# A change to a kernel

A Trainium2 kernel in raw Bass. Each change is traced through the code before it is run; then its result is given, and at the end why.

## The inputs

From the reference program:

~~~python
D_MODEL = 1024
BATCH = 1
SEQ = 256
DEPTH = 2
DEC_BATCH = 1
DEC_SEQ = 64
PAST_LEN = 128
CHUNK = 64
Q_BLOCK = 128
HEAD_DIM = 64
MIX_WIDTH = D_MODEL
H_MEM = 4
MEM_WIDTH = H_MEM * HEAD_DIM
SELF_WIDTH = MIX_WIDTH - MEM_WIDTH
H_A = SELF_WIDTH // (2 * HEAD_DIM)
H_B = SELF_WIDTH // HEAD_DIM
N_MEM = 256
N_BUCKETS = 32
REL_MAX_DIST = 128
D_FF = ((8 * D_MODEL // 3 + 127) // 128) * 128
N_A = DEPTH // 2
N_B = DEPTH - N_A
EPS = 1e-6
NEG_INF = -1e30
SCALE = HEAD_DIM ** -0.5
kernel_name = 'yoco_diff_fox_streaming_step'
~~~

The reference program's inputs, by name, type and shape:

~~~text
x_prompt: float32 [1, 256, 1024]
x_sample: float32 [1, 64, 1024]
mem_prompt: float32 [1, 256, 1024]
cache_a_k: float32 [1, 1, 128, 6, 2, 64]
cache_a_v: float32 [1, 1, 128, 6, 128]
cache_b_k: float32 [1, 128, 12, 64]
cache_b_v: float32 [1, 128, 12, 64]
cache_b_logf: float32 [1, 128, 12]
cache_mem_k: float32 [2, 1, 256, 4, 64]
cache_mem_v: float32 [2, 1, 256, 4, 64]
rel_table: float32 [32, 6]
g_ffn1: float32 [2, 1024]
w_ffn1_in: float32 [2, 1024, 5632]
w_ffn1_out: float32 [2, 2816, 1024]
g_attn: float32 [2, 1024]
g_ffn2: float32 [2, 1024]
w_ffn2_in: float32 [2, 1024, 5632]
w_ffn2_out: float32 [2, 2816, 1024]
w_out: float32 [2, 1024, 1024]
g_mem: float32 [2, 1024]
w_mkv: float32 [2, 1024, 512]
g_qm: float32 [2, 64]
g_km: float32 [2, 64]
w_in_a: float32 [1, 1024, 2560]
g_qa: float32 [1, 64]
g_ka: float32 [1, 64]
lam_q1: float32 [1, 64]
lam_k1: float32 [1, 64]
lam_q2: float32 [1, 64]
lam_k2: float32 [1, 64]
g_sub: float32 [1, 128]
w_in_b: float32 [1, 1024, 1024]
g_qb: float32 [1, 64]
g_kv: float32 [1024]
w_kv: float32 [1024, 1548]
b_f: float32 [12]
g_kb: float32 [64]
~~~

## The kernel

This version passes the check below. Parts that the changes do not touch are left out, as marked.

~~~python
import math
from contextlib import ExitStack
import concourse.bass as bass
import numpy as np
from concourse import mybir
F32 = mybir.dt.float32
F32R = mybir.dt.float32r
ALU = mybir.AluOpType
ACT = mybir.ActivationFunctionType
AX = mybir.AxisListType
P = 128
D = 1024
KD = D // P
D_FF = 2816
KF = D_FF // P
ROWS_P, ROWS_S, PAST, N_MEM = 256, 64, 128, 256
R = ROWS_P + ROWS_S
HD = 64
H_A, H_B, H_MEM = 6, 12, 4
N_BUCKETS = 32
EPS = 1e-6
SCALE = HD ** -0.5
NEG = -1e30
LAM_INIT = 0.8 - 0.6 * math.exp(-0.3 * 0)
BLK = KD * 256
BLK_OUT = (KF // 2) * P
NREL = ROWS_P + P - 1
GAIN = {n: KD * i for i, n in enumerate(
    ["mem0", "mem1", "ffn1_0", "attn_0", "ffn2_0", "kv", "ffn1_1", "attn_1", "ffn2_1"])}
HGAIN = {n: 9 * KD + i for i, n in enumerate(
    ["qa", "ka", "qm0", "qm1", "km0", "km1", "qb", "kb", "sub"])}
NGAIN = 9 * KD + 9
STAGES = [("in0", 11, 44, KD), ("mkv0", 1, 4, KD), ("mkv1", 1, 4, KD), ("out0", 8, 8, 0), ("pa", 5, 20, KD), ("wo0", 2, 8, 0),
          ("in1", 11, 44, KD), ("out1", 8, 8, 0), ("kv", 3, 12, KD),
          ("in2", 11, 44, KD), ("out2", 8, 8, 0), ("pb", 2, 8, KD), ("wo1", 2, 8, 0),
          ("in3", 11, 44, KD), ("out3", 8, 8, 0)]
PAIR0, TILE0, XN0 = {}, {}, {}
_n = _t = _x = 0
for _name, _pairs, _tiles, _xs in STAGES:
    PAIR0[_name], TILE0[_name], XN0[_name] = _n, _t, _x
    _n, _t, _x = _n + _pairs, _t + _tiles, _x + _xs
NEXT = {a[0]: b[0] for a, b in zip(STAGES, STAGES[1:])}
KIND = {"mkv": BLK, "in": BLK, "out": BLK_OUT, "pa": BLK, "pb": BLK, "wo": BLK, "kv": BLK}
def block_size(stage):
    return KIND[stage.rstrip("0123456789")]
NORM = {"in0": 0, "mkv0": 1, "pa": 2, "in1": 3, "kv": 4, "pb": 5, "in3": 6}
HNORM = {"mkv0": (0, 2, 0), "mkv1": (1, 2, 2), "pa_k": (2, 6, 4), "pa_q": (3, 6, 10), "pa_m": (4, 2, 16),
         "sub": (5, 6, 18), "kv": (6, 6, 24), "pb_m": (7, 2, 30), "pb_q": (8, 6, 32)}
IN_MS = ("pa_q", "pb_m")
HEAD_FREE = {"mkv0": 0, "mkv1": 1, "pa_k": 2, "pa_q": 2, "pa_m": 3, "sub": 5, "kv": 6, "pb_m": 7, "pb_q": 7}
AUX0 = {"mkv0": 0}
AUX0["mkv1"] = AUX0["mkv0"] + 2 + 2
AUX0["pa_k"] = AUX0["mkv1"] + 2 + 2
AUX0["pa_q"] = AUX0["pa_k"] + 6
AUX0["pa_v"] = AUX0["pa_q"] + 4
AUX0["pa_q4"] = AUX0["pa_v"] + 5
AUX0["pa_m"] = AUX0["pa_q4"] + 2
AUX0["kv"] = AUX0["pa_m"] + 2
AUX0["dec"] = AUX0["kv"] + 1 + 6 + 1 + 6
AUX0["pb_m"] = AUX0["dec"] + 2
WF = KD * HD + HD
def offsets(sizes):
    at, table = 0, {}
    for name, n in sizes:
        table[name] = (at, n)
        at += n
    return table, at
EARLY_AT, EARLY = offsets([("gain", NGAIN), ("ones_d", 1), ("eps", 1), ("ident", P)])
SELECT_AT, SELECT = offsets([("selq", 14 + P), ("selo", 15 + P), ("spread", 8 * P)])
LATE_AT, LATE = offsets([("causal", 256), ("zero", 1), ("bf", H_B), ("clf", H_B)])
CHUNKED = [(0, 0, 0, 0, 64), (1, 0, 64, 128, 128), (2, 0, 192, 256, 192), (3, 1, 0, 512, 256), (4, 1, 256, 768, 192)]
SQUARE = [(0, 0, 0, 0, 128), (1, 0, 128, 128, 256), (0, 1, 0, 384, 128), (1, 1, 128, 512, 256), (2, 1, 384, 768, 192)]
SHARE = 96
def attention_units(layer):
    heads, memory = [], []
    for t in range(6):
        if layer == 0:
            heads.append(dict(kind="diff", tile=t, q=[t] * 5, segs=SQUARE,
                              turn=[(0, 0, 0), (128, 0, 128), (256, 0, 256), (768, 1, 384), (896, 1, 448)]))
            continue
        heads.append(dict(kind="fox", tile=t, q=[t] * 5, segs=CHUNKED,
                          turn=[(0, 0, 0), (128, 0, 128), (256, 0, 256), (384, 1, 0),
# ... lines 83 to 94 stand in the diff
LAST = len(START) - 1
HALF_AT = {3: 0, 4: 1}
ROW_BANK = [4, 5, 2, 3, 4, 5]
STORED = {"in1": 16 * 6, "in2": 16 * 7}
UNITS = [attention_units(0), attention_units(1)]
NU = len(UNITS[0])
EW = 1024
DEC = 832
DEC_HI = 640
def encoder_kernel(nc, a):
    ctx = ExitStack()
    with ctx:
        def sb(name, shape, dt=F32, where=ctx):
            return where.enter_context(nc.sbuf_tensor(name, shape, dt))
        def sem(name):
            return ctx.enter_context(nc.semaphore(name))
        raw = [sb(f"raw{s}", [P, BLK]) for s in range(2)]
        whi = [sb(f"whi{s}", [P, BLK], F32R) for s in range(2)]
        wlo = [sb(f"wlo{s}", [P, BLK], F32R) for s in range(2)]
        x = sb("x", [P, KD, R])
        with ExitStack() as region:
            ew12 = sb("ew12", [P, 2, EW], F32, region)
            sb("between", [P, EW], F32, region)
        xhi = sb("xhi", [P, KD, R], F32R)
        xlo = sb("xlo", [P, KD, R], F32R)
        with ExitStack() as region:
            hhi = sb("hhi", [P, KF, R], F32R, region)
            hlo = sb("hlo", [P, KF, R], F32R, region)
        with ExitStack() as region:
            wfs = sb("wfs", [P, WF], F32R, region)
        with ExitStack() as region:
            sb("below", [P, 14 * R], F32, region)
            dec = sb("dec", [P, DEC], F32R, region)
        qk = sb("qk", [P, 14, R])
        vT = sb("vT", [P, 6, R])
        mixhi = sb("mixhi", [P, KD, R], F32R)
        mixlo = sb("mixlo", [P, KD, R], F32R)
        with ExitStack() as region:
            sb("beneath", [P, 8 * R], F32, region)
            memt = sb("memt", [P, KD, N_MEM], F32, region)
        sb("under", [P, 8 * R])
        bias_s = sb("bias_s", [P, H_A, 192])
        dgq = sb("dgq", [P, 2, 4, P])
        minus = sb("minus", [P, P])
        sb("above", [P, 8 * R - H_A * 192 - 9 * P])
        rt0, rt1, rt2 = sb("rt0", [P, R]), sb("rt1", [P, R]), sb("rt2", [P, R])
        with ExitStack() as region:
            turns = sb("turns", [P, DEC + DEC_HI], F32R, region)
        with ExitStack() as region:
            gate = sb("gate", [P, 2, R], F32, region)
            silu = sb("silu", [P, 2, R], F32, region)
            up = sb("up", [P, 2, R], F32, region)
            hid = sb("hid", [P, 2, R], F32, region)
            lz = sb("lz", [P, 3, H_B], F32, region)
            lt = sb("lt", [P, 6, 3, H_B], F32, region)
            sq = sb("sq", [P, 2, R], F32, region)
            wf = sb("wf", [P, WF], F32, region)
        pt = sb("pt", [P, 2, EW])
        ew0 = sb("ew0", [P, EW])
        dg = sb("dg", [P, 2, HD])
        sb("beyond", [P, 2, 4, HD])
        idd = sb("idd", [P, HD])
        hsq = sb("hsq", [P, R])
        ew = [ew0[:], ew12[:, 0], ew12[:, 1]]
# ... lines 159 to 186 left out
        early = sb("early", [P, EARLY])
        select = sb("select", [P, SELECT], F32R)
        late = sb("late", [P, LATE])
        gsub = sb("gsub", [P, 1])
        lam = sb("lam", [P, 4])
        nb = sb("nb", [P, 2, 5])
        sm = sb("sm", [P, 2, 5])
        rc = sb("rc", [P, 2, 5])
        lf = sb("lf", [P, 3, H_B])
        lf8 = sb("lf8", [P, 4, H_B])
        lf8_hi = sb("lf8_hi", [P, 3 * H_B + P], F32R)
        lf8_lo = sb("lf8_lo", [P, 3 * H_B + P], F32R)
        zT = qk[0:H_B, 13, :]
        scratch = nc.dram_tensor("bias_scratch", [64, H_A, NREL + 1], F32, kind="Internal").ap()
        pairs = [ctx.enter_context(nc.psum_tensor(f"pair{i}", [P, 1024], F32)) for i in range(2)]
        banks = [pairs[i // 2][:, 512 * (i % 2):512 * (i % 2) + 512] for i in range(4)]
        banks += [ctx.enter_context(nc.psum_tensor(f"bank{i}", [P, 512], F32)) for i in (4, 5)]
        aux = [banks[4], banks[5]]
        OB = ctx.enter_context(nc.psum_tensor("outs", [P, 1024], F32))
        MS, HS = OB[:, 0:512], OB[:, 512:1024]
        def part(array, offsets, name):
            o, n = offsets[name]
            return array[:, o:o + n]
        ident, gain, ones_d, epsc = (part(early, EARLY_AT, n) for n in ("ident", "gain", "ones_d", "eps"))
        selq, selo, spread = (part(select, SELECT_AT, n) for n in ("selq", "selo", "spread"))
        causal, zero, bfb, clf = (part(late, LATE_AT, n) for n in ("causal", "zero", "bf", "clf"))
        def out_tile_of(t):
            return qk[:, t if t < 6 else t + 6, :]
        def tile_a(j):
            return qk[:, 6 + j, :] if j < 6 else qk[:, j - 6, :] if j < 12 else vT[:, j - 12, :] if j < 18 else qk[:, j - 6, :]
        def tile_b(j):
            return qk[:, 6 + j, :] if j < 2 else qk[:, j - 2, :]
        def pair_of(column):
            return spread[:, column * P:(column + 1) * P]
        landed = [sem(f"landed{s}") for s in range(2)]
        hi_ready = [sem(f"hi_ready{s}") for s in range(2)]
        lo_ready = [sem(f"lo_ready{s}") for s in range(2)]
        half_used = sem("half_used")
        acc_ready = sem("acc_ready")
        acc_free = sem("acc_free")
        xn_hi = sem("xn_hi")
        xn_lo = sem("xn_lo")
        sq_ready = sem("sq_ready")
        ssum_step = sem("ssum_step")
        ms_ready = sem("ms_ready")
        root = sem("root")
        r_ready = sem("r_ready")
        hsq_ready = sem("hsq_ready")
        hsq_raw = sem("hsq_raw")
        hlo_ready = sem("hlo_ready")
        hstat = sem("hstat")
        hr_ready = sem("hr_ready")
        aux_ready = sem("aux_ready")
        aux_free = sem("aux_free")
        silu_out = sem("silu_out")
        hid_ready = sem("hid_ready")
        hh_ready = sem("hh_ready")
        hl_ready = sem("hl_ready")
        s_ready = sem("s_ready")
        s_taken = sem("s_taken")
        exp_done = sem("exp_done")
        rc_ready = sem("rc_ready")
        w_ready = sem("w_ready")
        w_first = sem("w_first")
# ... lines 251 to 256 stand in the diff
        o_taken = sem("o_taken")
        mix_hi = sem("mix_hi")
        mix_lo = sem("mix_lo")
        sub_row = sem("sub_row")
        sub_scaled = sem("sub_scaled")
        sub_hi = sem("sub_hi")
        sub_lo = sem("sub_lo")
        sub_rest = sem("sub_rest")
        zeroed = sem("zeroed")
        d_turns = sem("d_turns")
        dec_hi = sem("dec_hi")
        lf_step = sem("lf_step")
        lf_act = sem("lf_act")
        lf_ready = sem("lf_ready")
        wf_hi_ready = sem("wf_hi_ready")
        wf_lo_ready = sem("wf_lo_ready")
        lam_sum = sem("lam_sum")
        lam_exp = sem("lam_exp")
        trel_ready = sem("trel_ready")
        bias_in = sem("bias_in")
        dve_chain = sem("dve_chain")
        d_mem = sem("d_mem")
        d_piece = [sem(f"d_piece{q}") for q in range(LAST)]
        d_piece1 = [sem(f"d_piece1{q}") for q in range(LAST)]
        piece1_hi = sem("piece1_hi")
        ones_there = sem("ones_there")
        d_third = sem("d_third")
        first_half = sem("first_half")
        third_hi = sem("third_hi")
        third_lo = sem("third_lo")
        piece1_lo = sem("piece1_lo")
        piece_hi = sem("piece_hi")
        wo_half = sem("wo_half")
        kv_half = sem("kv_half")
        mkv_half = sem("mkv_half")
        hs_ready = sem("hs_ready")
        hs_free = sem("hs_free")
        wo_half_lo = sem("wo_half_lo")
        piece_lo = sem("piece_lo")
        d_early = sem("d_early")
        d_x = [sem(f"d_x{q}") for q in range(LAST + 1)]
        d_const = sem("d_const")
        d_cache_a = sem("d_cache_a")
        d_cache_b = sem("d_cache_b")
        d_scratch = sem("d_scratch")
        d_bias = sem("d_bias")
        d_out = sem("d_out")
        const_loads = [(select, a["select"]), (late, a["late"]), (hot, a["hot"]), (table, a["table"]),
                       (lamv, a["lamv"])]
        CONST = 16 * len(const_loads)
        weights = {"mkv0": a["w_mkv"][0:2], "mkv1": a["w_mkv"][2:4], "pa": a["w_in_a"], "pb": a["w_in_b"],
                   "kv": a["w_kv"], "wo0": a["w_out"][0:4], "wo1": a["w_out"][4:8],
                   "in0": a["w_ffn1_in"][0:22], "in1": a["w_ffn2_in"][0:22],
                   "in2": a["w_ffn1_in"][22:44], "in3": a["w_ffn2_in"][22:44],
                   "out0": a["w_ffn1_out"][0:16], "out1": a["w_ffn2_out"][0:16],
                   "out2": a["w_ffn1_out"][16:32], "out3": a["w_ffn2_out"][16:32]}
        block = ctx.enter_context(nc.Block())
        @block.sync
        def _(sp):
            def load_pair(stage, i, n):
                size = block_size(stage)
                for s in range(2):
                    if not isinstance(n, int) or n >= 1:
# ... lines 320 to 402 left out
        def _(pe):
# ... lines 404 to 439 left out
            def head_broadcast(hn, f0, w, tiles=None):
                idx, s_n, _ = HNORM[hn]
# ... lines 442 to 446 left out
            def turn_slot(f, src, blocks):
                wait_aux(f)
                for v, lo, n, at in blocks:
                    last = nc.tensor.transpose(aux[f % 2][0:n, at:at + P], src[:, v, lo:lo + n], ident[:])
                last.then_inc(aux_ready, 1)
            def turn_values(f0, src, tiles, chunks):
                f = f0
                for lo, n in chunks:
                    for v0 in range(0, tiles, 4):
                        turn_slot(f, src, [(v, lo, n, (v - v0) * P) for v in range(v0, min(v0 + 4, tiles))])
# ... lines 457 to 575 left out
                                           slot == 0, slot == 1, each)
                            last.then_inc(acc_ready if slot else half_used, 1)
                        if after:
                            after(2 * i + q)
                body(0, True)
                if after:
                    for i in range(1, 4):
                        body(i, False)
                else:
                    with pe.Fori(1, 4) as i:
                        body(i, False)
            def attention(layer):
                units, u0 = UNITS[layer], NU * layer
                def scores(i):
                    if i >= len(units):
                        return
                    unit, u = units[i], u0 + i
                    pair = banks[2 * (i % 2):2 * (i % 2) + 2]
                    if unit["kind"] == "diff":
                        square_scores(unit["tile"], pair, i, u)
                        return
                    last_of = {seg[1]: n for n, seg in enumerate(unit["segs"])}
                    for n, (c, b, at, _, keys) in enumerate(unit["segs"]):
                        first = n == 0 or unit["segs"][n - 1][1] != b
                        qt = unit["q"][n]
                        fox = unit["kind"] == "fox"
                        if first and i >= 2 and not fox:
                            pe.wait_ge(s_taken, 2 * (u - 2) + b + 1)
                        if fox and n == 0:
                            pe.wait_ge(s_taken, 2 * (u - 2) + 2)
                            for bank, lo, w in ((0, 0, 384), (1, 384, 448)):
                                mm(pair[bank][:, 0:w], pair_of(unit["tile"]), dec[:, lo:lo + w], start=True, stop=False)
                        t = unit["tile"]
                        for h in range(2):
                            own = slice(HD * h, HD * h + HD)
                            q = qk[own, qt if layer else qt + 6, 64 * c:64 * c + 64]
                            if fox:
                                keyed = [(kbT[own, t, 0:keys], 0)] if c < 4 else [
                                    (ckT[own, t, :], 0), (kbT[own, t, ROWS_P:R], PAST)]
                            elif unit["kind"] == "mem":
                                keyed = [(kmT[own, layer, t - 6, :], 0)]
                            else:
                                keyed = [(cmk[own, qt - 6, :], 0)]
                            for k, to in keyed:
                                last = mm(pair[b][own, at + to:at + to + k.shape[-1]], q, k, start=not fox,
                                          stop=not fox or last_of[b] == n and to == keyed[-1][1])
                        if last_of[b] == n:
                            last.then_inc(s_ready, 1)
                def square_scores(t, pair, i, u):
                    if i >= 2:
                        pe.wait_ge(s_taken, 2 * (u - 2) + 2)
                    own = [slice(0, HD), slice(HD, P)]
                    for at, rows, keys in ((0, slice(0, P), P), (P, slice(P, 2 * P), 2 * P)):
                        for h in range(2):
                            mm(pair[h][:, at:at + keys], qk[own[h], t, rows], qk[own[h], 6 + t, 0:keys],
                               start=True, stop=True)
                    sample = slice(ROWS_P, R)
                    for b, at, keyed in ((0, 384, lambda o: ckT[o, t, 0:SHARE]), (1, 384, lambda o: ckT[o, t, SHARE:PAST]),
                                         (1, 384 + PAST - SHARE, lambda o: qk[o, 6 + t, sample])):
                        for o in own:
                            k = keyed(o)
                            last = mm(pair[b][o, at:at + k.shape[-1]], qk[o, t, sample], k, start=True, stop=True)
                        if at != 384 or b == 0:
                            last.then_inc(s_ready, 1)
# ... lines 640 to 645 stand in the diff
                            if diff:
                                pe.wait_ge(w_ready, 2 * u + 1)
                            else:
                                pe.wait_ge(w_first, u - 5)
                            if layer == 0 or i >= 3:
                                pe.wait_ge(pads_clear, 3 * layer + min(i + 1 - 3 * layer, 3))
                            pe.wait_ge(aux_free, aux_by[layer][i])
# ... lines 653 to 659 stand in the diff
                            last = mm(aux[to // 256][:, to % 256:to % 256 + HD], rows, dg[:, u % 2, :],
                                      start=True, stop=True)
                        elif diff:
                            out, qt = aux[to // 256][:, to % 256:to % 256 + P], min(n, 1)
                            mm(out, rows, dgq[:, u % 2, qt, :], start=True, stop=False)
                            if n == 0:
                                pe.wait_ge(w_ready, 2 * u + 2)
                            last = mm(out, ew[u % 3][:, 384 + at:384 + at + P], dgq[:, u % 2, 2 + qt, :],
# ... lines 668 to 679 stand in the diff
                    two = [slice(0, HD), slice(HD, P)]
                    def weights_of(lo, n, h):
                        return w[:, lo:lo + n * P].rearrange("p (c e r) -> p c e r", c=n, e=2)[:, :, h, :]
# ... lines 683 to 693 stand in the diff
                                          start=c == 0, stop=c == 1)
# ... lines 695 to 700 stand in the diff
                                          start=start, stop=stop)
                    else:
                        q = HD
                        mm(OB[:, 0:4 * q], vrow[:, 0, own], w[:, 0:4 * q], start=True, stop=False)
                        mm(OB[:, 2 * q:4 * q], vrow[:, 1, own], w[:, 4 * q:6 * q], start=False, stop=True)
                        mm(OB[:, 4 * q:5 * q], cv[:, own], w[:, 6 * q:7 * q], start=True, stop=False)
                        last = mm(OB[:, 4 * q:5 * q], vrow[:, 2, own], w[:, 7 * q:8 * q], start=False, stop=True)
                    last.then_inc(av_done, 1)
                def sub_rows(tiles):
                    for t in tiles:
                        if t == 0:
                            pe.wait_ge(hr_ready, HNORM["sub"][0] + 1)
                            pe.wait_ge(s_taken, 18)
                        if t >= 4:
                            pe.wait_ge(sub_scaled, t - 3)
                        mm(banks[ROW_BANK[t]][:, 0:R], spread[:, HD * t:HD * t + 1].broadcast_to([P, P]),
                           rs[:, 0:R], start=True, stop=True).then_inc(sub_row, 1)
                def between():
                    pe.wait_ge(pt_first, u0 + step[0] + 1)
                    pe.wait_ge(pt_second, u0 + step[0] + 1)
                step = [0]
                def run_heads_first():
                    pe.wait_ge(acc_free, TILE0["pa"] + 20)
                    scores(1)
                    for i in range(len(units)):
                        step[0] = i
                        turns_of(i)
                        scores(i + 2)
                        if i == 0:
                            between()
                            head_broadcast("pa_q", AUX0["pa_q4"] + 1, R, [5])
                        if i in (2, 3):
                            between()
                            head_broadcast("pa_m", AUX0["pa_m"] + i - 2, R, [i - 2])
                        if i == 7:
                            head_stat("sub", 5, R)
                        values(i)
                        if i == 8:
                            sub_rows(range(4))
                        if i == 0:
                            head_stat("pa_m", 0, R)
                            head_stat("pa_m", 1, R)
                        if i == 2:
                            head_stat("sub", 0, R)
                        if 2 <= i <= 5:
                            head_stat("sub", i - 1, R)
                def query_row(j):
                    pe.wait_ge(hr_ready, HNORM["pb_q"][0] + 1)
                    if j:
                        pe.wait_ge(hs_free, j)
                    mm(HS[:, 0:R], pair_of(j), rs[:, 0:R], start=True, stop=True).then_inc(hs_ready, 1)
                def run_memory_first():
                    turns_of(0)
                    pe.wait_ge(acc_free, TILE0["pb"] + 8)
                    scores(1)
                    head_stat("pb_q", 4, R)
                    head_stat("pb_q", 5, R)
                    values(0)
                    scores(2)
                    turns_of(1)
                    query_row(0)
                    values(1)
                    pe.wait_ge(hs_free, 1)
                    query_row(1)
# ... lines 765 to 849 left out
            V_CHUNKS = [(0, P), (P, P), (256, 64)]
            pe.wait_ge(ones_there, 1)
            for _ in range(15):
# ... lines 853 to 882 left out
            scores_b, attention_b, _ = attention(1)
# ... lines 884 to 922 left out
            def tail_kv(i, j):
                f = AUX0["kv"] + 1
                if i == 1 and j < 3:
                    if j == 0:
                        pe.wait_ge(acc_free, TILE0["kv"] + 12)
                    lo, n = V_CHUNKS[j]
                    turn_slot(f + 2 * j, vT, [(v, lo, n, v * P) for v in range(4)])
                    turn_slot(f + 2 * j + 1, vT, [(v, lo, n, (v - 4) * P) for v in (4, 5)])
                if i == 1 and j == 3:
                    f += 6
                    wait_aux(f)
                    for c, lo in enumerate((0, 128, 192)):
                        last = nc.tensor.transpose(aux[f % 2][:, 16 * c:16 * c + H_B], zT[:, lo:lo + P],
# ... lines 936 to 977 left out
        def _(act):
# ... lines 979 to 988 left out
            def split_half(stage, q):
                slot, half = q // 2, slice(q % 2 * BLK // 2, (q % 2 + 1) * BLK // 2)
# ... lines 991 to 993 left out
                nc.scalar.activation(whi[slot][:, half], raw[slot][:, half], ACT.Copy
# ... lines 995 to 1068 left out
                        act.wait_ge(hid_ready, m0 + 2 * i + c + 1)
                        settle()
                        nc.scalar.activation(hhi[:, bass.ds(2 * i + c, 1), :], hid[:, c:c + 1, :], ACT.Copy
                                             ).then_inc(hh_ready, 1)
                if after:
                    for i in range(4):
                        body(i, None)
                        after(i)
                with act.Fori(4 if after else 0, 10) as i:
                    body(i, None)
                body(10, block_size(NEXT[stage]))
            def ffn_out(stage, gname, xn, after=None):
                n0, t0 = PAIR0[stage], TILE0[stage]
                def body(i, size):
                    for q in range(2):
                        d = 2 * i + q
                        nsz = size if (size is not None and q == 1) else BLK_OUT
                        if nsz:
                            split_hi(0, n0 + d + 1, nsz, half_used, hu0[stage] + d + 1)
                        last = isinstance(i, int) and d == 7
                        if nsz and not last:
                            split_hi(1, n0 + d + 1, nsz, acc_ready, t0 + d + 1)
                        if xn:
                            act.wait_ge(ssum_step, KD * NORM[xn] + d - 1)
                            act.wait_ge(acc_free, t0 + d + 1)
                            settle()
                            nc.scalar.activation(xhi[:, bass.ds(d, 1), :], x[:, bass.ds(d, 1), :],
                                                 ACT.Identity, scale=gain[:, bass.ds(GAIN[gname] + d, 1)]
                                                 ).then_inc(xn_hi, 1)
                            nc.scalar.activation(sq[:, q, :], x[:, bass.ds(d, 1), :].rearrange("p o r -> p (o r)"),
                                                 ACT.Square).then_inc(sq_ready, 1)
                        if nsz and last:
                            split_hi(1, n0 + d + 1, nsz, acc_ready, t0 + d + 1)
                if after:
                    for i in range(3):
                        body(i, None)
                        after(2 * i + 1)
                else:
                    with act.Fori(0, 3) as i:
                        body(i, None)
                body(3, block_size(NEXT[stage]) if stage in NEXT else 0)
            def mix_out(stage, layer, gname, xn):
                n0, t0 = PAIR0[stage], TILE0[stage]
                for j in range(8):
                    pair, slot, col = j // 4, (j // 2) % 2, j % 2
                    if j == 0:
                        split_hi(0, n0 + 1, BLK, acc_ready, t0 + 2)
                    act.wait_ge(acc_free, t0 + j + 1)
                    input_hi(x[:, j, :], xhi[:, j, :], gname, j)
                    stream_square(NORM[xn], j, x[:, j, :], R)
                    if col == 1 and j > 1:
                        split_hi(slot, n0 + pair + 1, BLK, acc_ready, t0 + j + 1)
            def attention(layer):
                units, u0 = UNITS[layer], NU * layer
                def exps(i, bank):
                    if i >= len(units):
                        return
                    unit, u = units[i], u0 + i
                    act.wait_ge(s_taken, 2 * u + bank + 1)
                    for n, (_, b, _, at, keys) in enumerate(unit["segs"]):
                        if b == bank:
                            v = ew[u % 3][:, at:at + keys]
                            last = nc.scalar.activation(v, v, ACT.Exp, bias=nb[:, u % 2, n:n + 1], scale=-1.0,
                                                        accum_out=sm[:, u % 2, n:n + 1])
# ... lines 1133 to 1139 stand in the diff
                    nc.scalar.activation(pt[:, u % 2, 0:w], aux[0][:, 0:w], ACT.Copy).then_inc(pt_first, 1)
                def out_hi(i):
                    unit, u = units[i], u0 + i
                    t = unit["tile"]
                    act.wait_ge(o_taken, u + 1)
                    if unit["kind"] == "diff":
                        head_square("sub", t, out_tile_of(t), R)
                    elif unit["kind"] == "mem_s":
                        nc.scalar.activation(mixhi[:, 6:8, ROWS_P:R], qk[:, 12:14, ROWS_P:R], ACT.Copy
                                             ).then_inc(mix_hi, 1)
                    else:
                        w = R if unit["kind"] == "fox" else ROWS_P
                        nc.scalar.activation(mixhi[:, t, 0:w], out_tile_of(t)[:, 0:w], ACT.Copy
                                             ).then_inc(mix_hi, 1)
                def sub_tiles_hi(tiles):
                    for t in tiles:
                        act.wait_ge(sub_scaled, t + 1)
                        nc.scalar.activation(mixhi[:, t, :], out_tile_of(t), ACT.Copy).then_inc(sub_hi, 1)
                def first_exps():
                    exps(0, 0)
                    exps(0, 1)
                def out_copy(i):
                    unit, u = units[i], u0 + i
                    act.wait_ge(av_done, u + 1)
                    if unit["kind"] == "mem_s":
                        dst, o = qk[:, 12:14, ROWS_P:R], OB[:, 0:P].rearrange("p (c r) -> p c r", c=2)
                    else:
                        w = R if unit["kind"] == "fox" else ROWS_P
                        dst, o = out_tile_of(unit["tile"])[:, 0:w], OB[:, 0:w]
                    nc.scalar.activation(dst, o, ACT.Copy).then_inc(o_taken, 1)
# ... lines 1170 to 1175 stand in the diff
                    for i in range(len(units)):
                        if i < 7:
                            exps(i + 1, 1)
                        copy_first(i)
                        if i == 7:
                            exps(8, 1)
                            head_root("sub", R)
                        if 1 <= i < 7:
                            out_hi(i - 1)
                        if i == 1:
                            head_root("pa_m", R)
                        exps(i + 2, 0)
                        if i in HALF_AT:
                            split_half("wo0", HALF_AT[i])
                        if i == 8:
                            copy_rest(8)
                    out_hi(6)
                    out_hi(7)
                    split_half("wo0", 2)
                    out_hi(8)
                    sub_tiles_hi(range(6))
                    split_half("wo0", 3)
                def run_memory_first():
                    copy_first(0)
                    exps(1, 0)
                    exps(1, 1)
                    head_root("pb_q", R)
                    copy_first(1)
                    copy_rest(1)
                    out_hi(0)
                    exps(2, 0)
                    exps(2, 1)
                    out_copy(1)
                    out_hi(1)
                    exps(3, 0)
                    exps(3, 1)
                    copy_first(2)
                    copy_rest(2)
                    exps(4, 0)
                    out_copy(2)
                    out_hi(2)
                    for i in range(3, len(units)):
                        if i < 7:
                            exps(i + 1, 1)
                        if i >= 4:
                            out_copy(i - 1)
                        copy_first(i)
                        if i == 7:
                            exps(8, 1)
                        if i >= 4:
                            out_hi(i - 1)
                        if 4 <= i < 6:
                            split_half("wo1", i - 4)
                        exps(i + 2, 0)
                        if i == 7:
                            split_half("wo1", 2)
                            split_half("wo1", 3)
                    out_hi(len(units) - 1)
                return first_exps, run_memory_first if layer else run_heads_first
            hu0 = {"out0": 0, "out1": 8, "out2": 16, "out3": 24}
            act.dma_start(early[:], a["early"]).then_inc(d_early, 16)
            act.dma_start(raw[1][:, 0:256], weights["in0"][1][:, 0:256]).then_inc(d_piece1[0], 16)
            nc.scalar.preload_act_table_set("natural_log_exp_and_others")
            act.wait_ge(d_early, 16)
# ... lines 1240 to 1315 left out
            def decays_hi(j):
# ... lines 1317 to 1319 left out
                for q, (lo, w) in enumerate(((0, 384), (384, 448))):
                    f = AUX0["dec"] + q
                    act.wait_ge(aux_ready, f + 1)
                    nc.scalar.activation(dec[0:H_B, lo:lo + w], aux[f % 2][0:H_B, 0:w], ACT.Copy
# ... lines 1324 to 1331 left out
        def _(dve):
# ... lines 1333 to 1344 left out
            def split_half(stage, q):
                slot, half = q // 2, slice(q % 2 * BLK // 2, (q % 2 + 1) * BLK // 2)
# ... lines 1347 to 1351 left out
                tt(wlo[slot][:, half], raw[slot][:, half], f32(whi[slot][:, half]), ALU.subtract
# ... lines 1353 to 1361 left out
            def row_norm(stage, w):
                v, half = newton(MS[:, 0:w], P, w, (rt0, rt1, rt2))
                stt(out=r[:, 0:w], in0=v, scalar=-3.0, in1=half, op0=ALU.add, op1=ALU.mult).then_inc(r_ready, 1)
                dve.wait_ge(r_ready, NORM[stage] + 1)
            def head_root(hn, w, tmp=(rt0, rt1, rt2)):
                src = MS if hn in IN_MS else HS
                v, half = newton(src[0:64, 0:w], 64, w, tmp)
                val = tmp[0]
                stt(out=val[0:64, 0:w], in0=v, scalar=-3.0, in1=half, op0=ALU.add, op1=ALU.mult)
                link(stt(out=rs[0:64, 0:w], in0=v, scalar=-3.0, in1=half, op0=ALU.add, op1=ALU.mult))
# ... lines 1372 to 1380 left out
            def take_values(f0, tiles, chunks, dst):
                f = f0
                for c, (_, n) in enumerate(chunks):
# ... lines 1384 to 1394 left out
            def input_lo(src, at, k, w, lo=xlo, hi=xhi):
                stt(out=lo[:, k, 0:w], in0=src, scalar=gain[:, at:at + 1], in1=f32(hi[:, k, 0:w]),
                    op0=ALU.mult, op1=ALU.subtract).then_inc(xn_lo, 1)
            def inputs_lo(stage, gname, src, w, lo=xlo, hi=xhi, tiles=range(KD)):
                for k in tiles:
                    dve.wait_ge(xn_hi, XN0[stage] + k + 1)
                    input_lo(src(k), GAIN[gname] + k, k, w, lo, hi)
# ... lines 1402 to 1508 left out
            def attention(layer):
                units, u0 = UNITS[layer], NU * layer
                def maxima(i, bank):
# ... lines 1512 to 1514 left out
                    if bank == 0 and u >= 3:
                        dve.wait_ge(pt_ready, u - 2)
                    dve.wait_ge(s_ready, 2 * u + bank + 1)
                    for n, (c, b, at, to, keys) in enumerate(unit["segs"]):
# ... lines 1519 to 1522 left out
                        if unit["kind"] == "diff" and c == 2:
# ... lines 1524 to 1526 left out
                        elif unit["kind"] == "diff":
                            add = bias8[:, unit["tile"], 128 - 128 * c:128 - 128 * c + keys]
                        elif unit["kind"] == "fox":
# ... lines 1530 to 1536 left out
                def invert(i, bank, scaled=False):
# ... lines 1538 to 1544 left out
                    if (unit["kind"] == "diff" or bank == 1) and not scaled:
# ... lines 1546 to 1548 left out
                    for n in own:
                        _, _, _, at, keys = unit["segs"][n]
# ... lines 1551 to 1553 left out
                def invert_both(i):
# ... lines 1555 to 1559 left out
                    for n, (_, bank, _, at, keys) in enumerate(unit["segs"]):
# ... lines 1561 to 1564 left out
                def copy_second(i):
                    unit, u = units[i], u0 + i
                    dve.wait_ge(pt_ready, u + 1)
                    if u >= 2:
                        dve.wait_ge(av_done, u - 1)
                    if unit["kind"] == "diff":
                        dst, src = pt[:, u % 2, 256:512], aux[1][:, 0:256]
                    else:
                        w = unit["turned"][1]
                        dst, src = pt[:, u % 2, 512:512 + w], aux[1][:, 0:w]
                    nc.vector.tensor_copy(dst, src).then_inc(pt_second, 1)
                def out_tile(i):
# ... lines 1577 to 1579 left out
                    if unit["kind"] == "mem_s":
                        dst, o = qk[:, 12:14, ROWS_P:R], OB[:, 0:P].rearrange("p (c r) -> p c r", c=2)
                    else:
                        w = R if unit["kind"] in ("fox", "diff") else ROWS_P
# ... lines 1584 to 1835 left out
            def decays_lo(j):
                if j != 3:
                    return
                for q, (lo, w) in enumerate(((0, 384), (384, 448))):
                    f = AUX0["dec"] + q
                    dve.wait_ge(dec_hi, q + 1)
                    tt(dec[32:32 + H_B, lo:lo + w], aux[f % 2][0:H_B, 0:w], f32(dec[0:H_B, lo:lo + w]), ALU.subtract
# ... lines 1843 to 1858 left out
        def _(pool):
# ... lines 1860 to 1885 left out
            def clear_pads(n, pads=(64, 448, 960)):
                for lo in pads:
                    last = nc.gpsimd.memset(ew[n][:, lo:lo + 64], 0.0)
                last.then_inc(pads_clear, 1)
            def attention(layer):
                units, u0 = UNITS[layer], NU * layer
                def normalise(i):
# ... lines 1893 to 1895 left out
                    if unit["kind"] == "diff":
                        if u >= 2:
                            pool.wait_ge(pt_ready, u - 1)
# ... lines 1899 to 1912 left out
                    for n, (_, b, _, at, keys) in enumerate(unit["segs"]):
# ... lines 1914 to 1917 left out
                def out_lo(i):
                    unit, u = units[i], u0 + i
                    t = unit["tile"]
                    if unit["kind"] == "diff":
                        return
                    pool.wait_ge(mix_hi, 3 * layer + i - (6 if layer == 0 else 0) + 1)
                    if unit["kind"] == "mem_s":
                        nc.gpsimd.tensor_tensor(mixlo[:, 6:8, ROWS_P:R], qk[:, 12:14, ROWS_P:R],
                                                mixhi[:, 6:8, ROWS_P:R].bitcast(F32), ALU.subtract).then_inc(mix_lo, 1)
                    else:
                        w = R if unit["kind"] == "fox" else ROWS_P
# ... lines 1929 to 1950 left out
                def run_memory_first():
                    for i in range(len(units)):
                        if 3 <= i < 6:
                            pool.wait_ge(pt_ready, u0 + i - 2)
# ... lines 1955 to 1977 left out
            for half in range(2):
                own = slice(64 * half, 64 * half + 64)
                for dst, first, w in ((bias8, 127 - 64 * half, 256), (bias_s, 127, 192)):
# ... lines 1981 to 2002 left out
def _t5_bucket(rel):
    half = N_BUCKETS // 2
    exact = half // 2
    n = np.abs(rel)
    nf = np.maximum(n, 1).astype(np.float32)
    large = exact + (np.log(nf / np.float32(exact)) / np.float32(math.log(128 / exact))
                     * np.float32(half - exact)).astype(np.int32)
    return np.where(rel > 0, half, 0) + np.where(n < exact, n, np.minimum(large, half - 1))
def _constants():
# ... lines 2012 to 2016 left out
    def turn(first, middle, keys):
        j, k = first + p[:, None], np.arange(keys)[None, :]
        return ((j > k).astype(f) - (j > middle).astype(f)) * (j >= 0)
    chunks = [turn(0, 64 * c + 32, 64 * c + 64) for c in range(4)] + [turn(0, 160, 192)]
    new = turn(64, 160, 192)
    new[0:64] = 0.0
    turns = np.concatenate(chunks + [turn(P, 64 * c + 32, 64 * c + 64) for c in (2, 3)] + [new], axis=1)
# ... lines 2024 to 2082 left out
def kernel(**inputs):
# ... lines 2084 to 2087 left out
    aps = {k[3:]: nc.dram_tensor(k, v.shape, F32, kind="ExternalInput").ap() for k, v in arrays.items()}
    aps.update({k: nc.dram_tensor(k, s, F32, kind="ExternalOutput").ap() for k, s in OUTPUTS.items()})
# ... lines 2090 to 2105 left out
~~~

## The check

Each version is built for the chip and then run in the instruction-level simulator with its race detector on. The run must end, and the outputs must be finite and agree with the reference within bounds. A version can fail by a data race, a semaphore race, a deadlock, NaN or inf, wrong values, a read of memory that it has not written, or a refusal by the build. The simulator fills memory that was never written with NaN and refuses most reads of bytes that still belong to an earlier tile. The race detector takes semaphore waits and drains, with what follows from them, as order. Queue order serves between TensorE's matmuls and transposes, except in the row-tile case below; on another engine it does not order a compute instruction's write after an earlier compute instruction's read, whatever the distance. It also counts as data races, when nothing orders them, two engines on one PSUM bank and 32-partition quadrant, reads included; two matmuls from different row tiles of one tiling mode into one bank and quadrant; and two Pool instructions in which different Q7 cores both read or both write the same 16 partitions, the cores being counted from each operand's start partition. A wait on an engine's compute instruction covers its earlier compute instructions. Most reads of SBUF or PSUM bytes last written under another tensor's name are refused, padding included.

## Change 1, to the kernel above

~~~diff
--- before.py
+++ after.py
@@ -83,12 +83,11 @@
                                 (512, 0, 384), (640, 1, 128), (768, 1, 256), (896, 1, 384)],
                           turned=(512, 512)))
     memory.append(dict(kind="mem_s", tile=6, q=[6, 7], segs=[(4, 0, 0, 0, 256), (4, 1, 0, 512, 256)],
-                       turn=[(0, 0, 0), (128, 1, 0), (512, 0, 128), (640, 1, 128)], turned=(256, 256)))
+                       turn=[(0, 0, 0), (512, 0, 128), (128, 1, 0), (640, 1, 128)], turned=(256, 256)))
     for t in (6, 7):
         memory.append(dict(kind="mem", tile=t, q=[t] * 4,
                            segs=[(c, c // 2, 256 * (c % 2), 256 * c, 256) for c in range(4)],
-                           turn=[(0, 0, 0), (128, 1, 0), (256, 0, 128), (384, 1, 128),
-                                 (512, 0, 256), (640, 1, 256), (768, 0, 384), (896, 1, 384)],
+                           turn=[(k * 256 + b * 128, b, k * 128) for b in range(2) for k in range(4)],
                            turned=(512, 512)))
     return memory + heads if layer else heads + memory
 START = [(0, 1), (1, 2), (2, 4), (4, 6), (6, 8)]
@@ -251,6 +250,7 @@
         pads_clear = sem("pads_clear")
         w_second = sem("w_second")
         pt_ready = sem("pt_ready")
+        turned_first = sem("turned_first")
         pt_first = sem("pt_first")
         pt_second = sem("pt_second")
         av_done = sem("av_done")
@@ -640,6 +640,8 @@
                 def turns_of(i):
                     unit, u = units[i], u0 + i
                     diff = unit["kind"] == "diff"
+                    firsts = sum(b == 0 for _, b, _ in unit["turn"])
+                    seconds = 4 if unit["kind"] == "fox" else firsts // 2
                     for n, (at, b, to) in enumerate(unit["turn"]):
                         half = len(unit["turn"]) // 2
                         if n == 0:
@@ -653,7 +655,7 @@
                             if u >= 1:
                                 pe.wait_ge(pt_first, u)
                                 pe.wait_ge(pt_second, u)
-                        if n == half and not diff:
+                        if n == seconds and not diff:
                             pe.wait_ge(w_second, u - 5)
                         rows = ew[u % 3][:, at:at + P]
                         if diff and b == 1:
@@ -668,12 +670,15 @@
                                       start=False, stop=True)
                         else:
                             last = nc.tensor.transpose(aux[b][:, to:to + P], rows, ident[:])
+                            if n == firsts - 1:
+                                last.then_inc(turned_first, 1)
                     last.then_inc(pt_ready, 1)
                 def values(i):
                     unit, u = units[i], u0 + i
                     t, w = unit["tile"], pt[:, u % 2, :]
                     pe.wait_ge(pt_first, u + 1)
-                    pe.wait_ge(pt_second, u + 1)
+                    if unit["kind"] == "diff":
+                        pe.wait_ge(pt_second, u + 1)
                     if u >= 1:
                         pe.wait_ge(o_taken, u)
                     own = slice(t * P, (t + 1) * P)
@@ -683,11 +688,15 @@
                     if unit["kind"] == "mem_s":
                         for q in range(2):
                             for c in range(2):
+                                if c == 1 and q == 0:
+                                    pe.wait_ge(pt_second, u + 1)
                                 for h in range(2):
                                     last = mm(OB[two[h], q * HD:(q + 1) * HD], cmv[:, c, q * P + h * HD:q * P + (h + 1) * HD],
                                               weights_of(512 * c + q * P, 1, h), start=c == 0, stop=c == 1)
                     elif unit["kind"] == "mem":
                         for c in range(2):
+                            if c == 1:
+                                pe.wait_ge(pt_second, u + 1)
                             for h in range(2):
                                 at = (t - 6) * P + h * HD
                                 last = mm(OB[two[h], 0:256], vm[:, layer, c, at:at + HD], weights_of(512 * c, 4, h),
@@ -695,6 +704,8 @@
                     elif unit["kind"] == "fox":
                         for v, out, lo, n, start, stop in ((vrow[:, 0], 0, 0, 4, True, False), (vrow[:, 1], 2, 4, 2, False, True),
                                                            (cv, 4, 6, 1, True, False), (vrow[:, 2], 4, 7, 1, False, True)):
+                            if lo == 4:
+                                pe.wait_ge(pt_second, u + 1)
                             for h in range(2):
                                 at = t * P + h * HD
                                 last = mm(OB[two[h], out * HD:(out + n) * HD], v[:, at:at + HD], weights_of(lo * P, n, h),
@@ -1133,7 +1144,10 @@
                     last.then_inc(exp_done, 1)
                 def copy_first(i):
                     unit, u = units[i], u0 + i
-                    act.wait_ge(pt_ready, u + 1)
+                    if unit["kind"] == "diff":
+                        act.wait_ge(pt_ready, u + 1)
+                    else:
+                        act.wait_ge(turned_first, u - 5)
                     if u >= 2:
                         act.wait_ge(av_done, u - 1)
                     w = 256 if unit["kind"] == "diff" else unit["turned"][0]
@@ -1170,6 +1184,7 @@
                 def copy_rest(i):
                     unit, u = units[i], u0 + i
                     lo, w = 512, unit["turned"][1]
+                    act.wait_ge(pt_ready, u + 1)
                     nc.scalar.activation(pt[:, u % 2, lo:lo + w], aux[1][:, 0:w], ACT.Copy).then_inc(pt_second, 1)
                 def run_heads_first():
                     exps(1, 0)
~~~

### Trace

1. The diff, hunk by hunk.
- `turn` lists of `mem_s` and `mem`: transposes are regrouped so bank 0 (`aux[0]`) comes before bank 1. The `fox` list is context and unchanged.
- New semaphore `turned_first`.
- `turns_of`: new counts `firsts` and `seconds`; the `w_second` wait moves from `n == half` to `n == seconds`.
- `turns_of`: the transpose at `n == firsts - 1` increments `turned_first`.
- `values`: the leading `pt_second` wait stays only for `diff`. For `mem_s`, `mem` and `fox` it moves inside.
- `copy_first`: non-`diff` units wait on `turned_first` at `u - 5` in place of `pt_ready` at `u + 1`.
- `copy_rest`: gains a wait on `pt_ready` at `u + 1`.

2. Are the regrouped lists the same sets? `mem` becomes (0,0,0), (256,0,128), (512,0,256), (768,0,384), (128,1,0), (384,1,128), (640,1,256), (896,1,384). All eight old triples are there. `mem_s` becomes (0,0,0), (512,0,128), (128,1,0), (640,1,128): four old triples. No block moves in `pt`, so values are unaffected by the reordering.

3. Does `w_second` still come before the first read of the second half of `ew`?
- `mem`: `firsts` = 4 and `seconds` = 2; n = 2 is at = 512, while n = 0 and 1 read 0 and 256, both below 512.
- `mem_s`: `firsts` = 2 and `seconds` = 1; n = 1 is at = 512.
- `fox`: `seconds` = 4, and n = 4 is at = 512.
- In each case the wait stands directly ahead of the first column at or above 512. Its value `u - 5` is untouched.

4. Counts of `turned_first`. Layer 0 is `heads + memory`, so u = 0..5 are `diff` and u = 6, 7, 8 are memory. Layer 1 is u = 9, 10, 11 memory and 12..17 `fox`. One increment per non-`diff` unit gives u - 5 after unit u: u = 6 gives 1, u = 9 gives 4, u = 17 gives 12. The wait value matches, and only TensorE increments, so neither a stall nor a mixed-increment race arises from the count.

5. Which transpose carries the increment? For `mem`, n = 3 is (768,0,384), the last into `aux[0]`; for `mem_s`, n = 1 is (512,0,128), also the last. The Trainium skill's TensorE page states that matmuls complete in program order, and a transpose is such a matmul, so this signal covers the earlier ones. After it TensorE writes only `aux[1]`, another bank, while ScalarE reads `aux[0]`. The memory units hold.

6. The same question for `fox`. Its list, by n: 0 (0,0,0), 1 (128,0,128), 2 (256,0,256), 3 (384,1,0), 4 (512,0,384), 5 (640,1,128), 6 (768,1,256), 7 (896,1,384). Blocks with b == 0 are n = 0, 1, 2, 4, so `firsts` = 4 and the increment sits on n = 3. That one writes `aux[1][:, 0:128]`. The last `aux[0]` write, n = 4 into `aux[0][:, 384:512]`, comes after the signal, and is even held by `pe.wait_ge(w_second, u - 5)` at n = 4.

7. What does the reader do? For `fox`, `turned=(512, 512)`, so `copy_first` has w = 512 and reads `aux[0][:, 0:w]`, columns 0 to 511, once `turned_first` reaches u - 5. At u = 12 that is 7, reached at n = 3. Columns 384:512 are then still to be written by n = 4. The read and the write share bytes, bank and all four quadrants. Before the change, `pt_ready` on n = 7 covered n = 4.

8. Could another wait on ScalarE supply the order?
- `copy_first` also has `av_done` at u - 1, which is about unit u - 2, before these transposes.
- For i = 3 (u = 12) the loop first does `exps(4, 1)`, which waits on `s_taken` of unit 13. That follows `scores(4)`, not `turns_of(3)`, unless TensorE issues those scores after the turns.
- For i >= 4, `out_copy(i - 1)` waits on `av_done` at u, from `values(i - 1)`. The visible start of the TensorE order puts `values(0)` before `turns_of(1)`, so that wait does not cover the turns of unit i.
- TensorE's order for the `fox` units lies in lines left out; no printed line places `scores(i + 1)` or `values(i - 1)` after `turns_of(i)`.

9. In the other direction, does n = 4 wait for the copy? In `turns_of(u)` the `pt_first` wait asks for u, which is the preceding unit's copy. `w_second` comes from normalising the scores. Neither depends on `copy_first(u)`, so TensorE's n = 4 and ScalarE's read are unordered both ways. The PSUM page of the Trainium skill warns that a TensorE write and a ScalarE read in one bank and quadrant collide, with wrong data read.

10. The moved `pt_second` waits. `mem`: c = 0 reads `pt` 0:512 and c = 1 waits first. `mem_s`: c = 0 at q = 0 reads 0:128, and the wait at q = 0, c = 1 precedes column 512; q = 1 follows it. `fox`: lo = 0 reads 0:512, and lo = 4 starts at 512, after its wait. TensorE can finish no unit without passing the wait, so nothing is dropped.

11. `copy_rest` reads `aux[1]` and now waits on `pt_ready` itself, replacing what `copy_first` lent it. `copy_second` on VectorE keeps `dve.wait_ge(pt_ready, u + 1)`. Both bank 1 readers are ordered. No cycle appears: `turned_first` is met earlier than `pt_ready` was.

12. Weighing. Memory units are sound in both layers. The `fox` units break: `firsts - 1` names the last bank 0 transpose only in a list grouped by bank, and the `fox` list is not. The first fault to be met is expected at unit 12, between the ScalarE copy of `aux[0]` and the transpose into `aux[0][:, 384:512]`. Stale weights in `pt` would follow, but the unordered access would be reported ahead of them. The forecast is a data race; the remaining doubt is the unseen TensorE order.

Verdict before the run: it fails with a data race (chance of passing: 5 in 100).

### Result

The version failed with a data race.

~~~text
PsumBankConflict: PSUM bank conflict (core 0): Activation READ(bank4) and the earlier PE WRITE(bank4) both use PSUM bank 4, partitions 0-31, and nothing orders them: the earlier instruction is PE instruction #6581 and engine Activation is only synchronized with PE instructions through #6580.
Prior Instruction I-5439 :  PE Matmult wait:S[w_second]>=7 out=[dt.float32@bank4_set+384:[[512, 128], [1, 128]]] in=[dt.float32@early_set+83:[[211, 128], [1, 128]], dt.float32@ew0_set+512:[[1024, 128], [1, 128]]] start_tensor_calc=True stop_tensor_calc=True is_transpose=True tile_size=(128, 128) tile_position=(0, 0) 
Current Instruction I-7814 : ACT Activation wait:S[av_done]>=11 out=[dt.float32@pt_set:[[2048, 128], [1, 512]]] in=[dt.float32@bank4_set:[[512, 128], [1, 512]], 0, 1, 0] func=ActivationFunctionType.Copy  update:S[pt_first]++1
~~~

## Trying a fix

Steps 6 and 7 found it: PE #6581 (I-5439, `w_second` at 7, `bank4_set+384`) is unit 12's n = 4; Activation I-7814, `av_done` at 11, is `copy_first`, ordered only through #6580, the n = 3 signal. The increment must sit on the last transpose with b == 0.

~~~diff
--- before.py
+++ after.py
@@ -671,5 +671,5 @@
                         else:
                             last = nc.tensor.transpose(aux[b][:, to:to + P], rows, ident[:])
-                            if n == firsts - 1:
+                            if n == max(m for m, block in enumerate(unit["turn"]) if block[1] == 0):
                                 last.then_inc(turned_first, 1)
                     last.then_inc(pt_ready, 1)
~~~

For `fox` the signal moves to n = 4, behind every write that `copy_first` reads and behind the `w_second` wait; the later transposes write only `aux[1]`. Memory units keep n = 3 and n = 1. Each unit still increments once, so the counts hold. A remaining risk is left-out code that leaned on the earlier `pt_ready` wait in `copy_first`, or a race at the moved `pt_second` waits that this fault hid. A pass is likely. Chance of passing: 88 in 100.

The patched version passed the check.

The pass confirms that moving the increment to n = 4 for `fox` removes the reported conflict, though the patched version was not run on a chip. The patch cures the fault and keeps the change's early signal; on `fox` the copy also waits for n = 3, a bank 1 transpose. "must sit on the last transpose with b == 0" is too strict: a later transpose would order the read too. The moved `pt_second` waits were not tested alone.

## Why change 1 failed

`firsts - 1` gives the index of that last write only for a list that puts all its bank 0 blocks first.

On a chip (not run) it is harmful: the PSUM page says TensorE writing and ScalarE reading one bank and quadrant at once raises `PSUM_COLLISION` and spoils the read. Without overlap, the copy could still take columns 384:512 stale.

The trace in hindsight. Steps 6 and 7 decided it, and their indices and the value 7 at unit 12 recount. Step 8's TensorE order for `fox` units and step 9's "`w_second` comes from normalising the scores" rested on left-out lines. The failing run settles the doubt left in step 8: the message says nothing orders the pair. The cleared places in steps 3, 10 and 11 fit the pass of the patched version, which leaves those lines as the change wrote them and moves only the increment.

To carry over. When a completion signal moves from the last write of a group to the last write of one PSUM bank, list each unit kind's writes in issue order and confirm that any write to that bank and the quadrants read after the signalling index is ordered against the read by another wait or an explicit drain, above all for a list the change left unsorted.
